# A change to a kernel

A Trainium2 kernel in raw Bass. Each change is traced through the code before it is run; then its result is given, and at the end why.

## The inputs

From the reference program:

~~~python
D_MODEL = 1024
BATCH = 1
SEQ = 256
DEPTH = 2
N_MIXERS = 4
ALPHA = (2 * DEPTH) ** 0.25
BETA = (8 * DEPTH) ** -0.25
LN_EPS = 1e-5
D_FF = 2816
FFN_HALF = 0.5
RET_HEADS = 4
RET_DK = D_MODEL // RET_HEADS
RET_DV = 2 * RET_DK
RET_CHUNK = 128
ROPE_BASE = 10000.0
RET_GN_EPS = 1e-5
S5_WIDTH = D_MODEL
S5_GROUP = 16
S5_GROUPS = S5_WIDTH // S5_GROUP
S5_STATE = 64
S5_CHUNK = 128
S5_DT_MIN = 1e-3
S5_DT_MAX = 1e-1
RW_HEAD = 64
RW_HEADS = D_MODEL // RW_HEAD
RW_DECAY_LORA = 64
RW_AAA_LORA = 64
RW_GATE_LORA = 128
RW_GN_EPS = 64e-5
RW_N_MIX = 6
LRU_WIDTH = D_MODEL
LRU_BLOCKS = 4
LRU_BLOCK = LRU_WIDTH // LRU_BLOCKS
CONV_WIDTH = 4
LRU_C = 8.0
LRU_A_MIN = 0.9
LRU_A_MAX = 0.999
kernel_name = 'hybrid_ret_s5_rwkv7_rglru_trunk'
~~~

The reference program's inputs, by name, type and shape:

~~~text
x: float32 [1, 256, 1024]
ln_g: float32 [2, 3, 1024]
ln_b: float32 [2, 3, 1024]
ffn_w1: float32 [2, 2, 1024, 2816]
ffn_w3: float32 [2, 2, 1024, 2816]
ffn_w2: float32 [2, 2, 2816, 1024]
ret_w_in: float32 [1, 1024, 6144]
ret_w_out: float32 [1, 2048, 1024]
s5_w_in: float32 [1, 1024, 1024]
s5_a_re: float32 [1, 64, 64]
s5_a_im: float32 [1, 64, 64]
s5_b_re: float32 [1, 64, 64, 16]
s5_b_im: float32 [1, 64, 64, 16]
s5_c_re: float32 [1, 64, 16, 64]
s5_c_im: float32 [1, 64, 16, 64]
s5_d: float32 [1, 1024]
s5_log_step: float32 [1, 64]
s5_w_glu: float32 [1, 1024, 1024]
s5_w_out: float32 [1, 1024, 1024]
rw_mu: float32 [0, 6, 1024]
rw_w_r: float32 [0, 1024, 1024]
rw_w_k: float32 [0, 1024, 1024]
rw_w_v: float32 [0, 1024, 1024]
rw_w0: float32 [0, 1024]
rw_w1: float32 [0, 1024, 64]
rw_w2: float32 [0, 64, 1024]
rw_a0: float32 [0, 1024]
rw_a1: float32 [0, 1024, 64]
rw_a2: float32 [0, 64, 1024]
rw_g1: float32 [0, 1024, 128]
rw_g2: float32 [0, 128, 1024]
rw_k_k: float32 [0, 1024]
rw_k_a: float32 [0, 1024]
rw_r_k: float32 [0, 16, 64]
rw_lnx_g: float32 [0, 1024]
rw_lnx_b: float32 [0, 1024]
rw_w_o: float32 [0, 1024, 1024]
lru_w_in: float32 [0, 1024, 2048]
lru_conv_w: float32 [0, 4, 1024]
lru_conv_b: float32 [0, 1024]
lru_w_a: float32 [0, 4, 256, 256]
lru_b_a: float32 [0, 1024]
lru_w_x: float32 [0, 4, 256, 256]
lru_b_x: float32 [0, 1024]
lru_lambda: float32 [0, 1024]
lru_w_out: float32 [0, 1024, 1024]
~~~

## The kernel

This version passes the check below. Parts that the changes do not touch are left out, as marked.

~~~python
from contextlib import ExitStack
import concourse.bass as bass
from concourse import mybir
ALU = mybir.AluOpType
ACT = mybir.ActivationFunctionType
F32 = mybir.dt.float32
F32R = mybir.dt.float32r
P = 128
D = 1024
T = 256
NT = T // P
KD = D // P
DFF = 2816
KF = DFF // P
BLK = 256
NB_FFN = DFF // BLK
HEADS, DK, DV = 4, 256, 512
NB_RET = (2 * HEADS * DK + 2 * HEADS * DV) // 512
ALPHA = 4.0 ** 0.25
LN_EPS = 1e-5
GN_EPS = 1e-5
CH = 2048
RING = 4
PAIRS = 32
NC = T // 2
NPOW = 7
TURN = 6.283185307179586
TURN_PARTS = (6.28125, 1015 / 2 ** 19, -6.516827184555041e-07)
PI_DOWN = 3.1415925
ROUNDER = 12582912.0
CHUNK_FFN = [0, 65, 98, 143]
CHUNK_RET_IN, CHUNK_RET_OUT = 33, 57
CHUNK_S5_IN, CHUNK_GLU, CHUNK_S5_OUT = 131, 135, 139
N_CHUNKS = 176
U_FFN = [0, 24, 35, 48]
U_RET, U_LAST_HEAD, U_S5_IN = 11, 23, 46
_r = _z = 0
def _take(n, split):
    global _r, _z
    at = (_r, _z)
    _r += n
    if split:
        _z += n
    return at
TR_X, TR_FFN = {}, {}
TR_X[0] = _take(4, True)
TR_FFN[0] = _take(NB_FFN, True)
TR_BT = _take(9, False)
TR_X[1] = _take(4, True)
TR_QK = _take(8, False)
TR_HEAD = _take(8, True)
# ... lines 52 to 56 left out
TR_U = _take(2, False)
TR_X[5] = _take(4, True)
TR_FFN[3] = _take(NB_FFN, True)
def n_out_used(n):
    count = 0
    for first, last in ((22, 32), (57, 64), (87, 97), (120, 130), (139, 142), (165, 175)):
        count += max(0, min(n, last - 1) - first + 1)
    return count
def n_u_done(u):
    return u + 1 - (u > U_LAST_HEAD)
def n_sil(u):
    f = max(f for f in range(4) if U_FFN[f] <= u)
    return NB_FFN * f + u - U_FFN[f] + 1
def build(nc, ins, out):
    ctx = ExitStack()
    with ctx:
        def sb(name, shape, dt=F32):
            return ctx.enter_context(nc.sbuf_tensor(name, shape, dt))
        def sem(name):
            return ctx.enter_context(nc.semaphore(name))
# ... lines 77 to 95 left out
        def carve(at, *dims):
            n = 1
            for d in dims:
                n *= d
            v = region[:, at:at + n]
            if len(dims) == 1:
                return v
            if len(dims) == 2:
                v = v.rearrange("p (a b) -> p a b", a=dims[0])
            if len(dims) == 3:
                v = v.rearrange("p (a b c) -> p a b c", a=dims[0], b=dims[1])
            return v
# ... lines 108 to 137 left out
        U = [ctx.enter_context(nc.psum_tensor(f"U{i}", [P, 512], F32)) for i in range(2)]
        TR = [ctx.enter_context(nc.psum_tensor(f"TR{i}", [P, 512], F32)) for i in range(2)]
        A = ctx.enter_context(nc.psum_tensor("A", [P, 2048], F32))
        bank = [A[:, 512 * i:512 * i + 512] for i in range(4)]
        acc = [A[:, 1024 * t:1024 * t + 1024] for t in range(2)]
        bt_dram = nc.dram_tensor("bt_dram", (KD, P, 4 * P), F32).ap()
        ca_dram = nc.dram_tensor("ca_dram", (P, 2, KD, 4 * 16), F32).ap()
        tab_dram = nc.dram_tensor("tab_dram", (KD, P, 2 * 4 * NC), F32).ap()
# ... lines 146 to 179 left out
        y_in, act_gelu, act_hi, act_split = sem("y_in"), sem("act_gelu"), sem("act_hi"), sem("act_split")
        glu_used, glu_done, sig_done = sem("glu_used"), sem("glu_done"), sem("sig_done")
        z_done, z_hi, z_split = sem("z_done"), sem("z_hi"), sem("z_split")
        def gt_part(gt, b, i):
            v = gt[:, 2 * b:2 * b + 2, :] if isinstance(i, int) else gt[:, bass.ds(4 * i + 2 * b, 2), :]
            return v.rearrange("p a n -> p (a n)")
        def by_parity(src, k):
            return src.rearrange("p (k c a) -> p k a c", k=k, a=2)
        def from_parity(gt, k):
            return gt[:, k:k + 2, :].rearrange("p k (c a) -> p k a c", a=2)
# ... lines 190 to 192 left out
            def load(n, i=0, step=0):
                slot = n % RING
                if n >= RING:
                    sp.wait_ge(w_lo, n - RING + 1 + step * i)
                src = ins["wstream"][n] if step == 0 else \
                    ins["wstream"][bass.ds(n + step * i, 1), :, :].rearrange("a p n -> (a p) n")
                sp.dma_start(raw[:, slot, :], src).then_inc(raw_in[slot], 16)
            def loads(first, last):
                turns = (last - first) // RING
                with sp.Fori(0, turns) as i:
                    for k in range(RING):
                        load(first + k, i, RING)
                for n in range(first + turns * RING, last):
                    load(n)
# ... lines 207 to 227 left out
            def load_bt(kt):
                b = kt % 2
                if kt >= 2:
                    sp.wait_ge(bu_done, kt - 1)
                sp.dma_start(bt[:, b].rearrange("p a n -> p (a n)"), bt_dram[kt]).then_inc(bt_in[b], 16)
            def load_tab(kt):
                b = kt % 2
                if kt >= 2:
                    sp.wait_ge(g_im, kt - 1)
                    for m in (3, 2):
                        sp.wait_ge(prod_done[m], kt - 1)
                sp.dma_start(tab[:, b].rearrange("p a n -> p (a n)"), tab_dram[kt]).then_inc(tab_in[b], 16)
            def load_ct(kt):
                b = kt % 2
                if kt >= 2:
                    sp.wait_ge(y_done, kt - 1)
                sp.dma_start(ct[:, b, 0:2, :], ins["s5_c"][kt]).then_inc(ct_in[b], 16)
                for g in range(2):
                    half = slice(64 * g, 64 * g + 64)
                    for ri in range(2):
                        sp.dma_start(ct[half, b, 2 + ri, :].rearrange("p (i g n) -> p i g n", i=4, g=2)[:, :, g, :],
                                     ca_dram[half, ri, kt, :].rearrange("p (i n) -> p i n", i=4))\
                          .then_inc(ct_in[b], 16)
# ... lines 251 to 275 left out
        def _(pe):
            def w_row(n, k, cols):
                at = n % RING
                return [w[:, at, k * cols[1] + cols[0]:k * cols[1] + cols[0] + 512]
                        for w in (w_hi_sb, w_lo_sb)]
            def product(o, a_hi, a_lo, b_hi, b_lo, start, stop, **group):
                pe.matmul(o, a_hi, b_hi, start=start, stop=False, **group)
                pe.matmul(o, a_hi, b_lo, start=False, stop=False, **group)
                return pe.matmul(o, a_lo, b_hi, start=False, stop=stop, **group)
# ... lines 285 to 337 left out
            def begin_tr(r, i=0, dr=0):
                if r >= 2:
                    pe.wait_ge(t_free[r % 2], r // 2 + dr * i)
# ... lines 341 to 353 left out
            def split_x(l, t, h):
                r = TR_X[l][0] + 2 * t + h
                pe.wait_ge(t_free[r % 2], r // 2 + 1)
            def transpose_g(f, b, i=0):
                r = TR_FFN[f][0] + b
                begin_tr(r, i, 1)
                for t in range(NT):
                    pe.wait_ge(u_free[t], U_FFN[f] + b + 1 + 2 * i)
                for j in range(2):
                    for t in range(NT):
                        last = pe.transpose(TR[r % 2][:, 256 * j + P * t:256 * j + P * t + P],
                                            sil[:, t, P * j:P * j + P], ident[:, :])
                last.then_inc(t_done, 1)
# ... lines 367 to 373 left out
                def gt_ready(b):
                    r = TR_FFN[f][0] + b
                    pe.wait_ge(t_free[r % 2], r // 2 + 1)
# ... lines 377 to 411 left out
            def warm_up(n):
                for _ in range(n):
                    pe.matmul(U[1][:, 0:BLK], sil[:, 0, 0:P], sil[:, 0, :], start=True, stop=True)
# ... lines 415 to 417 left out
            def transpose_qk(b, t):
                r = TR_QK[0] + 2 * b + t
                begin_tr(r)
                pe.wait_ge(rot_done, 2 * b + t + 1)
                for m in range(4):
                    last = pe.transpose(TR[r % 2][:, P * m:P * m + P], rot[t][:, m // 2, m % 2, :], ident[:, :])
                last.then_inc(t_done, 1)
            def scores(h):
                if h == 0:
                    for r in (TR_QK[0] + 6, TR_QK[0] + 7):
                        pe.wait_ge(t_free[r % 2], r // 2 + 1)
                else:
                    pe.wait_ge(sc_masked, h)
                for j, cols in ((0, slice(0, 256)), (1, slice(128, 256))):
                    o = bank[0][:, 0:256] if j == 0 else bank[0][:, 256:384]
                    for d in range(2):
                        last = pe.matmul(o, kt_[:, 2 * h + d, P * j:P * j + P], qt[:, 2 * h + d, cols],
                                         start=d == 0, stop=d == 1)
                last.then_inc(sc_done, 1)
            def o_bank(h, t):
                return U[t][:, :] if h == HEADS - 1 else bank[1 + t]
            def attend(h):
                pe.wait_ge(sc_masked, h + 1)
                for t in range(NT):
                    pe.wait_ge(u_free[t], U_RET + 4 + 2 * h + 1)
                if h == HEADS - 1:
                    for t in range(NT):
                        pe.wait_ge(u_free[t], U_LAST_HEAD)
                elif h >= 1:
                    pe.wait_ge(o_read, 2 * h)
                pe.matmul(o_bank(h, 0), s_sb[:, 0, :], v_sb[:, 0, :], start=True, stop=True).then_inc(o_done, 1)
                pe.matmul(o_bank(h, 1), s_sb[:, 1, :], v_sb[:, 0, :], start=True, stop=False)
                pe.matmul(o_bank(h, 1), s_sb[:, 2, :], v_sb[:, 1, :], start=False, stop=True).then_inc(o_done, 1)
            def transpose_head(h):
                for t in range(NT):
                    r = TR_HEAD[0] + 2 * h + t
                    begin_tr(r)
                    pe.wait_ge(og_done, 2 * h + t + 1)
                    for m in range(4):
                        last = pe.transpose(TR[r % 2][:, P * m:P * m + P], og[:, t, P * m:P * m + P], ident[:, :])
                    last.then_inc(t_done, 1)
            for b in range(NB_RET):
                def between_tiles():
                    if 1 <= b <= 4:
                        transpose_qk(b - 1, 1)
                    if b == 5:
                        scores(0)
                    if b >= 6 and b % 2 == 0:
                        attend(b // 2 - 3)
                    if b >= 7 and b % 2 == 1:
                        scores((b - 5) // 2)
                        transpose_head((b - 7) // 2)
# ... lines 470 to 504 left out
            def transpose_u(t):
                r = TR_U[0] + t
                begin_tr(r)
                pe.wait_ge(u_free[t], U_S5_IN + 1)
                for k in range(4):
                    last = pe.transpose(TR[r % 2][:, P * k:P * k + P], gs[:, t, P * k:P * k + P], ident[:, :])
                last.then_inc(t_done, 1)
            def b_u(kt):
                pe.wait_ge(bt_in[kt % 2], 16 * (kt // 2 + 1))
                pe.wait_ge(upad_ready, kt + 1)
                if kt >= 2:
                    pe.wait_ge(bu_read, kt - 1)
                for ri in range(2):
                    for a in range(2):
                        last = pe.matmul(bank[2 * (kt % 2) + ri], bt[:, kt % 2, 2 * a + ri, :],
                                         upad[:, a].rearrange("p q n -> p (q n)"), start=a == 0, stop=a == 1)
                last.then_inc(bu_done, 1)
# ... lines 522 to 545 left out
            def glu(b, kds):
                for kd in kds:
                    n = CHUNK_GLU + 2 * (kd // 4) + b
                    if kd % 4 == 0:
                        pe.wait_ge(w_lo, n + 1)
# ... lines 551 to 562 left out
                    if kd == 3:
                        last.then_inc(glu_used, 1)
            b_u(2)
            for kt in range(KD):
# ... lines 567 to 580 left out
        def _(act):
            def prep(n, i=0, step=0, used=True):
                if n >= N_CHUNKS:
                    return
                slot = n % RING
                act.wait_ge(raw_in[slot], 16 * (n // RING + 1) + 4 * step * i)
                if not used:
                    act.wait_ge(out_used, n_out_used(n - RING))
                act.activation(w_hi_sb[:, slot, :], raw[:, slot, :], ACT.Copy).then_inc(w_hi, 1)
            def split_x(l, t):
                for h in range(2):
                    r = TR_X[l][0] + 2 * t + h
                    act.wait_ge(t_done, r + 1)
                    act.activation(xt_hi[:, 4 * h:4 * h + 4, P * t:P * t + P],
                                   TR[r % 2][:, :].rearrange("p (k n) -> p k n", k=4), ACT.Copy)\
                       .then_inc(t_hi, 1)
            def scale_x(l, t):
                act.activation(x[:, t, :], x[:, t, :], ACT.Copy, scale=ALPHA).then_inc(x_scaled, 1)
            def load_gb(norm):
                if norm > 0:
                    act.wait_ge(x_ready, 4 * norm)
                for j, name in enumerate(("ln_g", "ln_b")):
                    act.dma_start(gb[:, j, :], ins[name][norm:norm + 1, :].to_broadcast([P, D]))\
                       .then_inc(gb_in, 16)
            def open_stage(l, n, norm):
                if l == 0:
                    s5_exp_dt()
                    s5_trig()
                split_x(l, 0)
                if l == 0:
                    for m in range(2):
                        act.wait_ge(start_in[m], 16)
                        act.activation(w_hi_sb[:, m, 0:CH // 2], raw[:, m, 0:CH // 2], ACT.Copy).then_inc(start_hi, 1)
                        act.wait_ge(raw_in[m], 16)
                        act.activation(w_hi_sb[:, m, CH // 2:CH], raw[:, m, CH // 2:CH], ACT.Copy).then_inc(w_hi, 1)
                scale_x(l, 0)
                if l > 0:
                    prep(n + 2, used=False)
                if l == 1:
                    ret_constants()
                split_x(l, 1)
                scale_x(l, 1)
                if l == 0:
                    prep(n + 2)
                prep(n + 3)
                if norm is not None:
                    load_gb(norm)
            def silu_half(u, t, i=0):
                act.wait_ge(u_done[t], n_u_done(u) + 2 * i)
                act.activation(sil[:, t, :], U[t][:, 0:BLK], ACT.Silu).then_inc(sil_done[t], 1)
            def split_g(f, b, i=0):
                r = TR_FFN[f][0] + b
                act.wait_ge(t_done, r + 1 + 2 * i)
                act.activation(gt_part(gt_hi, b, i), TR[r % 2][:, :], ACT.Copy).then_inc(t_hi, 1)
            def ffn(f, l, norm, late=None):
                n, u = CHUNK_FFN[f], U_FFN[f]
                open_stage(l, n, norm)
                silu_half(u, 0)
                with act.Fori(0, (NB_FFN - 1) // 2) as i:
                    for b in (1, 2):
                        silu_half(u + b - 1, 1, i)
                        prep(n + 2 * b + 2, i, 4)
                        prep(n + 2 * b + 3, i, 4)
                        split_g(f, b - 1, i)
                        silu_half(u + b, 0, i)
                n += 2 * NB_FFN
                silu_half(u + NB_FFN - 1, 1)
                prep(n + 2)
                prep(n + 3)
                split_g(f, NB_FFN - 1)
                prep(n + 4, used=False)
                for p in range(4):
                    prep(n + 5 + 2 * p, used=False)
                    prep(n + 6 + 2 * p, used=False)
                    if late:
                        late(p)
            def s5_exp_dt():
                act.wait_ge(small_in, 16)
                act.activation(small[:, 3, :], small[:, 2, :], ACT.Exp).then_inc(p_dt, 1)
            def s5_trig():
                act.wait_ge(p_theta, 1)
                act.activation(small[:, 11, :], small[:, 4, :], ACT.Exp)
                act.activation(small[:, 12, :], small[:, 10, :], ACT.Sin)
                act.activation(small[:, 13, :], small[:, 10, :], ACT.Sin, scale=0.5).then_inc(p_trig, 1)
            def store_bt(p):
                for kt in (2 * p, 2 * p + 1):
                    r, b = TR_BT[0] + kt, kt % 2
                    act.wait_ge(t_done, r + 1)
                    if kt >= 2:
                        act.wait_ge(bt_out_free[b], 16 * (kt // 2))
                    act.activation(bt_out[:, b, :], TR[r % 2][:, :], ACT.Copy).then_inc(t_free[r % 2], 1)
                    act.wait_ge(t_free[r % 2], r // 2 + 1)
                    act.dma_start(bt_dram[kt], bt_out[:, b, :]).then_inc(bt_out_free[b], 16)
                if p < 3:
                    return
                r = TR_BT[0] + KD
                act.wait_ge(t_done, r + 1)
                act.activation(s5_t.rearrange("p k n -> p (k n)"), TR[r % 2][:, 0:16 * KD], ACT.Copy)\
                   .then_inc(t_free[r % 2], 1)
                act.wait_ge(p_ca, 2)
                act.dma_start(ca_dram.rearrange("p a k n -> p (a k n)"),
                              ca.rearrange("p a b n -> p (a b n)")).then_inc(ca_stored, 16)
            def ret_constants():
                for b in range(2):
                    act.wait_ge(bt_out_free[b], 16 * 4)
                act.wait_ge(ca_stored, 16)
                act.wait_ge(t_free[(TR_BT[0] + KD) % 2], (TR_BT[0] + KD) // 2 + 1)
                act.dma_start(cossin.rearrange("p a t n -> p (a t n)"), ins["cossin"]).then_inc(ret_const_in, 16)
                act.dma_start(masks.rearrange("p h a n -> p (h a n)"), ins["masks"]).then_inc(ret_const_in, 16)
            ffn(0, 0, 0, late=store_bt)
            def move_qk(b, t):
                r = TR_QK[0] + 2 * b + t
                act.wait_ge(t_done, r + 1)
                dst = qt if b < 2 else kt_
                j = 4 * (b % 2)
                act.activation(dst[:, j:j + 4, P * t:P * t + P],
                               TR[r % 2][:, :].rearrange("p (k n) -> p k n", k=4), ACT.Copy)\
                   .then_inc(t_free[r % 2], 1)
            def take_vg(b, t):
                if b < 4:
                    return
                h = (b - 4) // 2
                act.wait_ge(u_done[t], n_u_done(U_RET + b))
                if b % 2 == 0:
                    if h >= 1:
                        act.wait_ge(o_done, 2 * h)
                    act.activation(v_sb[:, t, :], U[t][:, :], ACT.Copy).then_inc(u_free[t], 1)
                else:
                    if h >= 1:
                        act.wait_ge(og_done, 2 * (h - 1) + t + 1)
                    act.activation(g_sb[:, t, :], U[t][:, :], ACT.Silu).then_inc(u_free[t], 1)
            def split_head(h):
                for t in range(NT):
                    r = TR_HEAD[0] + 2 * h + t
                    act.wait_ge(t_done, r + 1)
                    act.activation(gt_hi[:, 4 * h:4 * h + 4, P * t:P * t + P],
                                   TR[r % 2][:, :].rearrange("p (k n) -> p k n", k=4), ACT.Copy)\
                       .then_inc(t_hi, 1)
            n = CHUNK_RET_IN
            open_stage(1, n, 1)
            take_vg(0, 0)
            for b in range(1, NB_RET):
                if b <= 4:
                    move_qk(b - 1, 0)
                take_vg(b - 1, 1)
                if b < 5:
                    act.wait_ge(u_done[1], n_u_done(U_RET + b - 1))
                prep(n + 2 * b + 2)
                prep(n + 2 * b + 3)
                if b <= 4:
                    move_qk(b - 1, 1)
                if b >= 7 and b % 2 == 1:
                    split_head((b - 7) // 2)
                take_vg(b, 0)
            take_vg(NB_RET - 1, 1)
            n = CHUNK_RET_OUT
            prep(n + 2)
            prep(n + 3)
            split_head(HEADS - 1)
            for m in range(4, 10):
                prep(n + m, used=False)
            ffn(1, 2, 2)
            ffn(2, 3, 3)
            n = CHUNK_S5_IN
            open_stage(4, n, None)
            for t in range(NT):
                act.wait_ge(u_done[t], n_u_done(U_S5_IN))
                act.activation(gs[:, t, :], U[t][:, :], ACT.Copy).then_inc(u_free[t], 1)
            for t in range(NT):
                r = TR_U[0] + t
                act.wait_ge(t_done, r + 1)
                act.activation(ut[:, 0:4, :].rearrange("p k (a c) -> p k a c", a=2)[:, :, :, 64 * t:64 * t + 64],
                               by_parity(TR[r % 2][:, :], 4), ACT.Copy).then_inc(t_free[r % 2], 1)
            def pad_u(kt):
                if kt == 0:
                    for r in (TR_U[0], TR_U[0] + 1):
                        act.wait_ge(t_free[r % 2], r // 2 + 1)
                    act.wait_ge(zeroed, 1)
                else:
                    if kt == 4:
                        for h in range(2):
                            act.wait_ge(u_free[h], U_S5_IN + 2)
                    act.wait_ge(bu_done, kt)
                for i in range(4):
                    rows = slice(32 * i, 32 * i + 32)
                    last = act.activation(upad[rows, :, i, :], ut[rows, kt, :].rearrange("p (a n) -> p a n", a=2),
                                          ACT.Copy)
                last.then_inc(upad_ready, 1)
            pad_u(0)
            prep(n + 4)
            prep(n + 5)
            for h in range(2):
                act.wait_ge(u_done[h], n_u_done(U_S5_IN + 1))
                act.activation(ut[:, 4 + 2 * h:6 + 2 * h, :].rearrange("p k (a c) -> p k a c", a=2),
                               by_parity(U[h][:, :], 2), ACT.Copy)\
                   .then_inc(u_free[h], 1)
                pad_u(h + 1)
            prep(n + 6)
            prep(n + 7)
            def gelu_y(kt):
                act.wait_ge(y_in, kt + 1)
                act.activation(ut[:, kt, :], sil[:, kt % 2, :], ACT.Gelu_apprx_tanh).then_inc(act_gelu, 1)
                act.wait_ge(act_gelu, kt + 1)
                act.activation(xt_hi[:, kt, :], ut[:, kt, :], ACT.Copy).then_inc(act_hi, 1)
            pad_u(3)
            for kt in range(KD):
                if kt + 4 < KD:
                    pad_u(kt + 4)
                gelu_y(kt)
            act.wait_ge(h_im, KD)
            act.wait_ge(h_re, KD)
            load_gb(4)
            n = CHUNK_GLU + 4
            for b in range(2):
                act.wait_ge(glu_used, b + 1)
                prep(n + b)
            def sigmoid(j):
                act.wait_ge(glu_done, j + 1)
                act.activation(rotin[:, j, :], bank[j], ACT.Sigmoid).then_inc(sig_done, 1)
            def split_z(j):
                act.wait_ge(z_done, j + 1)
                act.activation(from_parity(gt_hi, 2 * j),
                               rotin[:, j, :].rearrange("p (k a c) -> p k a c", k=2, a=2), ACT.Copy)\
                   .then_inc(z_hi, 1)
            for j in range(4):
                sigmoid(j)
                if j == 2:
                    prep(n + 2)
                split_z(j)
            prep(n + 3)
            n = CHUNK_S5_OUT
            for m in range(4, 6):
                prep(n + m, used=False)
            ffn(3, 5, 5)
        @block.vector
        def _(dve):
            chain = [0]
            n_var = [0]
            def link(ins_):
                chain[0] += 1
                ins_.then_inc(dve_chain, 1)
                dve.wait_ge(dve_chain, chain[0])
            def prep(n, i=0, step=0):
                if n >= N_CHUNKS:
                    return
                slot = n % RING
                dve.wait_ge(w_hi, n + 1 + step * i)
                dve.tensor_tensor(w_lo_sb[:, slot, :], raw[:, slot, :], w_hi_sb[:, slot, :].bitcast(F32),
                                  ALU.subtract).then_inc(w_lo, 1)
            def split(dst, hi, r, z, i=0):
                dve.wait_ge(t_hi, z + 1 + 2 * i)
                src = TR[r % 2][:, :]
                if len(dst.shape) == 3:
                    src = src.rearrange("p (k n) -> p k n", k=4)
                dve.tensor_tensor(dst, src, hi.bitcast(F32), ALU.subtract).then_inc(t_free[r % 2], 1)
            def split_x(l, t):
                for h in range(2):
                    r, z = (v + 2 * t + h for v in TR_X[l])
                    split(xt_lo[:, 4 * h:4 * h + 4, P * t:P * t + P],
                          xt_hi[:, 4 * h:4 * h + 4, P * t:P * t + P], r, z)
            halves = [slice(512 * h, 512 * h + 512) for h in range(2)]
            def norm_sum(k, t, h, factor):
                cols = halves[h]
                if h == 0:
                    dve.wait_ge(x_scaled, 2 * k + t + 1)
                dve.wait_ge(acc_done, 4 * k + 2 * t + h + 1)
                link(dve.scalar_tensor_tensor(out=x[:, t, cols], in0=acc[t][:, cols], scalar=factor,
                                              in1=x[:, t, cols], op0=ALU.mult, op1=ALU.add))
                return dve.bn_stats(stats[:, t, 6 * h:6 * h + 6], x[:, t, cols])
            def norm_end(k, t, statistics):
                st = stats[:, t, :]
                link(statistics)
                link(dve.bn_aggr(st[:, 12:14], st[:, 0:12]))
                n_var[0] += 1
                dve.tensor_scalar(st[:, 14:15], st[:, 13:14], LN_EPS, None, ALU.add).then_inc(var_ready, 1)
                dve.wait_ge(gb_in, 32 * (k + 1))
                at = chain[0]
                for cols in halves:
                    chain[0] += 1
                    dve.scalar_tensor_tensor(out=x[:, t, cols], in0=x[:, t, cols], scalar=st[:, 12:13],
                                             in1=gb[:, 0, cols], op0=ALU.subtract, op1=ALU.mult)\
                       .then_inc(dve_chain, 1)
                dve.wait_ge(rstd_ready, n_var[0])
                for h, cols in enumerate(halves):
                    dve.wait_ge(dve_chain, at + h + 1)
                    dve.scalar_tensor_tensor(out=x[:, t, cols], in0=x[:, t, cols], scalar=st[:, 15:16],
                                             in1=gb[:, 1, cols], op0=ALU.mult, op1=ALU.add)\
                       .then_inc(x_ready, 1)
            def norm(k, factor, split_0=None):
                norm_sum(k, 0, 0, factor)
                norm_end(k, 0, norm_sum(k, 0, 1, factor))
                norm_sum(k, 1, 0, factor)
                if split_0:
                    split_0()
                norm_end(k, 1, norm_sum(k, 1, 1, factor))
            def open_stage(l, n, factor, first_read):
                if l > 0:
                    norm(l - 1, factor, split_0=lambda: split_x(l, 0))
                else:
                    split_x(0, 0)
                    for m in range(2):
                        for half, done, lo in ((0, start_hi, start_lo), (1, w_hi, w_lo)):
                            cols = slice(CH // 2 * half, CH // 2 * (half + 1))
                            dve.wait_ge(done, m + 1)
                            dve.tensor_tensor(w_lo_sb[:, m, cols], raw[:, m, cols], w_hi_sb[:, m, cols].bitcast(F32),
                                              ALU.subtract).then_inc(lo, 1)
                split_x(l, 1)
                if l > 0:
                    dve.wait_ge(w_lo, n + 2)
                prep(n + 2)
                first_read()
                prep(n + 3)
            def gate(u, t, i=0):
                dve.wait_ge(sil_done[t], n_sil(u) + 2 * i)
                dve.tensor_tensor(sil[:, t, :], sil[:, t, :], U[t][:, BLK:2 * BLK], ALU.mult)\
                   .then_inc(u_free[t], 1)
            def split_g(f, b, i=0):
                r, z = (v + b for v in TR_FFN[f])
                split(gt_part(gt_lo, b, i), gt_part(gt_hi, b, i), r, z, i)
            def ffn(f, l, factor):
                n, u = CHUNK_FFN[f], U_FFN[f]
                open_stage(l, n, factor, lambda: gate(u, 0))
                with dve.Fori(0, (NB_FFN - 1) // 2) as i:
                    for b in (1, 2):
                        gate(u + b - 1, 1, i)
                        prep(n + 2 * b + 2, i, 4)
                        prep(n + 2 * b + 3, i, 4)
                        split_g(f, b - 1, i)
                        gate(u + b, 0, i)
                n += 2 * NB_FFN
                gate(u + NB_FFN - 1, 1)
                prep(n + 2)
                prep(n + 3)
                split_g(f, NB_FFN - 1)
                for m in range(4, 12):
                    prep(n + m)
            def tt(out_, a, b, op):
                return dve.tensor_tensor(out_, a, b, op)
            are, aim, dt = small[:, 0, :], small[:, 1, :], small[:, 3, :]
            def s5_theta():
                dve.wait_ge(small_in, 16)
                tt(small[:, 18, :], are, are, ALU.mult)
                link(tt(small[:, 19, :], aim, aim, ALU.mult))
                link(tt(small[:, 17, :], small[:, 18, :], small[:, 19, :], ALU.add))
                link(dve.reciprocal(small[:, 17, :], small[:, 17, :]))
                dve.wait_ge(p_dt, 1)
                tt(small[:, 4, :], dt, are, ALU.mult)
                link(tt(small[:, 5, :], dt, aim, ALU.mult))
                link(dve.tensor_scalar(small[:, 6, :], small[:, 5, :], 1.0 / TURN, ROUNDER, ALU.mult, ALU.add))
                link(dve.tensor_scalar(small[:, 7, :], small[:, 6, :], ROUNDER, None, ALU.subtract))
                src = small[:, 5, :]
                for j, part in enumerate(TURN_PARTS):
                    link(dve.scalar_tensor_tensor(out=small[:, 8 + j, :], in0=small[:, 7, :], scalar=-part,
                                                  in1=src, op0=ALU.mult, op1=ALU.add))
                    src = small[:, 8 + j, :]
                dve.tensor_scalar(small[:, 10, :], small[:, 10, :], -PI_DOWN, PI_DOWN, ALU.max, ALU.min)\
                   .then_inc(p_theta, 1)
            dve.memset(sil[:, 0, :], 0.0).then_inc(warm_ready, 1)
            s5_theta()
            ffn(0, 0, 0.5)
            def rotate(b, t):
                if b >= 4:
                    return
                dve.wait_ge(u_done[t], n_u_done(U_RET + b))
                src = U[t][:, :].rearrange("p (h a n) -> p h a n", h=2, a=2)
                cos, sin = (cossin[:, j, t, :].unsqueeze(1).to_broadcast([P, 2, P]) for j in range(2))
                if b == 0 and t == 0:
                    dve.wait_ge(ret_const_in, 32)
                if b or t:
                    dve.wait_ge(rot_done, 2 * b + t)
                dve.tensor_tensor(rtmp[:, 0], src[:, :, 0], cos, ALU.mult)
                dve.tensor_tensor(rtmp[:, 1], src[:, :, 1], sin, ALU.mult)
                dve.tensor_tensor(rtmp[:, 2], src[:, :, 0], sin, ALU.mult)
                dve.tensor_tensor(rtmp[:, 3], src[:, :, 1], cos, ALU.mult).then_inc(u_free[t], 1)
                dve.wait_ge(u_free[t], U_RET + b + 1)
                if b:
                    dve.wait_ge(t_done, TR_QK[0] + 2 * b + t - 1)
                dve.tensor_tensor(rot[t][:, :, 0, :], rtmp[:, 0], rtmp[:, 1], ALU.subtract)
                dve.tensor_tensor(rot[t][:, :, 1, :], rtmp[:, 2], rtmp[:, 3], ALU.add).then_inc(rot_done, 1)
            def mask_scores(h):
                dve.wait_ge(sc_done, h + 1)
                if h >= 1:
                    dve.wait_ge(o_done, 2 * h)
                dve.tensor_tensor(s_sb[:, 0:2, :].rearrange("p a n -> p (a n)"), bank[0][:, 0:256],
                                  masks[:, h].rearrange("p a n -> p (a n)"), ALU.mult)
                dve.tensor_tensor(s_sb[:, 2, :], bank[0][:, 256:384], masks[:, h, 0, :], ALU.mult)\
                   .then_inc(sc_masked, 1)
            def norm_head(h, t):
                o = U[t][:, :] if h == HEADS - 1 else bank[1 + t]
                st = stats[:, t, :]
                dve.wait_ge(o_done, 2 * h + t + 1)
                if h >= 1:
                    dve.wait_ge(t_done, TR_HEAD[0] + 2 * (h - 1) + t + 1)
                link(dve.bn_stats(st[:, 0:6], o))
                link(dve.bn_aggr(st[:, 12:14], st[:, 0:6]))
                n_var[0] += 1
                dve.tensor_scalar(st[:, 14:15], st[:, 13:14], GN_EPS, None, ALU.add).then_inc(var_ready, 1)
                dve.wait_ge(u_free[t], U_RET + 5 + 2 * h + 1)
                read = u_free[t] if h == HEADS - 1 else o_read
                dve.scalar_tensor_tensor(out=og[:, t, :], in0=o, scalar=st[:, 12:13], in1=g_sb[:, t, :],
                                         op0=ALU.subtract, op1=ALU.mult).then_inc(read, 1)
                dve.wait_ge(read, U_LAST_HEAD + 1 if h == HEADS - 1 else 2 * h + t + 1)
                dve.wait_ge(rstd_ready, n_var[0])
                dve.tensor_scalar(og[:, t, :], og[:, t, :], st[:, 15:16], None, ALU.mult).then_inc(og_done, 1)
            def split_head(h):
                for t in range(NT):
                    r, z = (v + 2 * h + t for v in TR_HEAD)
                    split(gt_lo[:, 4 * h:4 * h + 4, P * t:P * t + P],
                          gt_hi[:, 4 * h:4 * h + 4, P * t:P * t + P], r, z)
            n = CHUNK_RET_IN
            open_stage(1, n, 0.5, lambda: rotate(0, 0))
            for b in range(1, NB_RET):
                rotate(b - 1, 1)
                prep(n + 2 * b + 2)
                prep(n + 2 * b + 3)
                if b >= 5 and b % 2 == 1:
                    mask_scores((b - 5) // 2)
                if b >= 7 and b % 2 == 1:
                    split_head((b - 7) // 2)
                if b >= 6 and b % 2 == 0:
                    for t in range(NT):
                        norm_head(b // 2 - 3, t)
                rotate(b, 0)
            n = CHUNK_RET_OUT
            prep(n + 2)
            prep(n + 3)
            for t in range(NT):
                norm_head(HEADS - 1, t)
            split_head(HEADS - 1)
            for m in range(4, 9):
                prep(n + m)
            ffn(1, 2, 1.0)
            ffn(2, 3, 0.5)
            n = CHUNK_S5_IN
            open_stage(4, n, 0.5, lambda: None)
            prep(n + 4)
            prep(n + 5)
            def turn_in(kt):
                cos, nsin = (tab[:, kt % 2, j, :] for j in range(2))
                re, im = bank[2 * (kt % 2)], bank[2 * (kt % 2) + 1]
                dve.wait_ge(tab_in[kt % 2], 16 * (kt // 2 + 1))
                dve.wait_ge(bu_done, kt + 1)
                if kt >= 1:
                    dve.wait_ge(g_im, kt)
                for m, (a, w) in enumerate(((re, cos), (im, nsin), (im, cos), (re, nsin))):
                    last = tt(rotin[:, m, :], a, w, ALU.mult)
                last.then_inc(bu_read, 1)
            def recur(kt):
                dve.wait_ge(bu_read, kt + 1)
                tt(rotin[:, 0, :], rotin[:, 0, :], rotin[:, 1, :], ALU.subtract)
                link(tt(rotin[:, 2, :], rotin[:, 2, :], rotin[:, 3, :], ALU.add))
                for j, (done, used) in enumerate(((g_re, prod_done[3]), (g_im, prod_done[2]))):
                    if kt >= 1:
                        dve.wait_ge(used, kt)
                    for q in range(4):
                        pair, at = 4 * kt + q, slice(NC * q, NC * q + NC)
                        last = dve.tensor_tensor_scan(
                            gs[:, j, at], s5_abar[:, 2, pair:pair + 1].to_broadcast([P, NC]),
                            rotin[:, 2 * j, at], 0.0, ALU.mult, ALU.add)
                    last.then_inc(done, 1)
            def turn_out_re(kt):
                dve.wait_ge(prod_done[1], kt + 1)
                if kt >= 1:
                    dve.wait_ge(y_done, kt)
                tt(h_sb[:, 0, :, 1:NC + 1], *(prod[:, m, :].rearrange("p (q n) -> p q n", q=4) for m in (0, 1)),
                   ALU.add).then_inc(h_re, 1)
            def add_du(kt):
                dve.wait_ge(y_done, kt + 1)
                if kt >= 2:
                    dve.wait_ge(act_gelu, kt - 1)
                dve.scalar_tensor_tensor(out=sil[:, kt % 2, :], in0=ut[:, kt, :], scalar=s5_d[:, kt:kt + 1],
                                         in1=U[kt % 2][:, 0:256], op0=ALU.mult, op1=ALU.add)\
                   .then_inc(y_in, 1)
            def split_act(kt):
                dve.wait_ge(act_hi, kt + 1)
                tt(xt_lo[:, kt, :], ut[:, kt, :], xt_hi[:, kt, :].bitcast(F32), ALU.subtract)\
                    .then_inc(act_split, 1)
            for kt in range(KD):
                turn_in(kt)
                if kt >= 1:
                    turn_out_re(kt - 1)
                recur(kt)
                if kt == KD - 1:
                    prep(n + 6)
                if kt >= 2:
                    add_du(kt - 2)
                if kt >= 3:
                    split_act(kt - 3)
            turn_out_re(KD - 1)
            prep(n + 7)
            for kt in (KD - 2, KD - 1):
                add_du(kt)
                split_act(kt - 1)
            split_act(KD - 1)
            for b in range(2):
                prep(n + 8 + b)
            for j in range(4):
                z = rotin[:, j, :]
                dve.wait_ge(sig_done, j + 1)
                tt(z, ut[:, 2 * j:2 * j + 2, :].rearrange("p k n -> p (k n)"), z, ALU.mult).then_inc(z_done, 1)
                if j == 2:
                    prep(n + 10)
                dve.wait_ge(z_hi, j + 1)
                tt(from_parity(gt_lo, 2 * j), z.rearrange("p (k a c) -> p k a c", k=2, a=2),
                   from_parity(gt_hi, 2 * j).bitcast(F32), ALU.subtract).then_inc(z_split, 1)
            prep(n + 11)
            prep(CHUNK_S5_OUT + 4)
            ffn(3, 5, 1.0)
            norm(5, 0.5)
        @block.gpsimd
        def _(pool):
            def tt(out_, a, b, op):
                return pool.tensor_tensor(out_, a, b, op)
            chain = [0]
            def link(ins_):
                chain[0] += 1
                ins_.then_inc(pool_chain, 1)
                pool.wait_ge(pool_chain, chain[0])
            n_var = [0]
            def prep(n):
                slot = n % RING
                pool.wait_ge(w_hi, n + 1)
                pool.wait_ge(w_lo, n)
                tt(w_lo_sb[:, slot, :], raw[:, slot, :], w_hi_sb[:, slot, :].bitcast(F32), ALU.subtract)\
                    .then_inc(w_lo, 1)
            def rsqrt(norms):
                for _ in range(norms):
                    for t in range(NT):
                        n_var[0] += 1
                        pool.wait_ge(var_ready, n_var[0])
                        tt(stats[:, t, 15:16], stats[:, t, 14:15], minus_half[:, :], ALU.pow)\
                            .then_inc(rstd_ready, 1)
            are, aim = small[:, 0, :], small[:, 1, :]
            def s5_factors():
                s = lambda j: small[:, j, :]
                pool.wait_ge(p_trig, 1)
                mag, sin, sin_half = s(11), s(12), s(13)
                cos, am1, den, t0, t1 = s(14), s(15), s(17), s(18), s(19)
                ar, ai = s5_abar[:, 0, :], s5_abar[:, 1, :]
                link(tt(t0, sin_half, sin_half, ALU.mult))
                link(pool.tensor_scalar(cos, t0, -2.0, 1.0, ALU.mult, ALU.add))
                tt(ai, mag, sin, ALU.mult)
                link(tt(ar, mag, cos, ALU.mult))
                link(pool.tensor_scalar(am1, ar, 1.0, None, ALU.subtract))
                tt(t0, am1, are, ALU.mult)
                link(tt(t1, ai, aim, ALU.mult))
                link(tt(t0, t0, t1, ALU.add))
                link(tt(s(20), t0, den, ALU.mult))
                tt(t0, ai, are, ALU.mult)
                link(tt(t1, am1, aim, ALU.mult))
                link(tt(t0, t0, t1, ALU.subtract))
                link(tt(s(21), t0, den, ALU.mult))
                pool.tensor_copy(s5_pow[:, 0, 0, :], cos)
                link(pool.tensor_scalar(s5_pow[:, 1, 0, :], sin, -1.0, None, ALU.mult))
                for k in range(1, NPOW + 1):
                    c, ns = s5_pow[:, 0, k - 1, :], s5_pow[:, 1, k - 1, :]
                    tt(t0, c, c, ALU.mult)
                    tt(t1, ns, ns, ALU.mult)
                    link(tt(s(22), c, ns, ALU.mult))
                    tt(s5_pow[:, 0, k, :], t0, t1, ALU.subtract)
                    link(tt(s5_pow[:, 1, k, :], s(22), s(22), ALU.add))
                tt(s5_abar[:, 2, :], mag, mag, ALU.mult).then_inc(p_f, 1)
            pool.memset(minus_half[:, :], -0.5)
            pool.memset(unit[:, 0, :], 1.0)
            link(pool.memset(unit[:, 1, :], 0.0))
            link(pool.memset(bz.rearrange("p a b c -> p (a b c)"), 0.0))
            s5_factors()
            pool.wait_ge(p_f, 1)
            pool.wait_ge(b_landed, 48)
            def times(factor, a, put, ops=(ALU.subtract, ALU.add)):
                f_re, f_im = (v.unsqueeze(2).to_broadcast([P, PAIRS, 16]) for v in factor)
                for ri, other in enumerate((1, 0)):
                    tt(bprod[:, 0], f_re, a[:, ri], ALU.mult)
                    link(tt(bprod[:, 1], f_im, a[:, other], ALU.mult))
                    put(ri, bprod[:, 0], bprod[:, 1], ops[ri])
            def put_diagonal(ri, a, b, op):
                for g in range(2):
                    half = slice(64 * g, 64 * g + 64)
                    step = tt(bz[half, ri, :, 16 * g:16 * g + 16], a[half], b[half], op)
                link(step)
            abar = (s5_abar[:, 0, :], s5_abar[:, 1, :])
            times((small[:, 20, :], small[:, 21, :]), b_in,
                  lambda ri, a, b, op: link(tt(bbar[:, ri], a, b, op)))
            times(abar, bbar, put_diagonal)
            for ri in range(2):
                for g in range(2):
                    half = slice(64 * g, 64 * g + 64)
                    step = pool.tensor_copy(bz[half, 2 + ri, :, 16 * g:16 * g + 16], bbar[half, ri])
            step.then_inc(bz_ready, 1)
            pool.wait_ge(bz_ready, 1)
            zeros = unit[:, 1, 0:1].unsqueeze(2).to_broadcast([P, PAIRS, 16])
            tt(c_cmp[:, 1], zeros, c_cmp[:, 1], ALU.subtract).then_inc(p_ca, 1)
            pool.wait_ge(p_ca, 1)
            tt(bprod[:, 0], abar[0].unsqueeze(2).to_broadcast([P, PAIRS, 16]), c_cmp[:, 0], ALU.mult)
            link(tt(bprod[:, 1], abar[1].unsqueeze(2).to_broadcast([P, PAIRS, 16]), c_cmp[:, 1], ALU.mult))
            link(tt(ca[:, 0], bprod[:, 0], bprod[:, 1], ALU.add))
            tt(bprod[:, 0], abar[1].unsqueeze(2).to_broadcast([P, PAIRS, 16]), c_cmp[:, 0], ALU.mult)
            link(tt(bprod[:, 1], abar[0].unsqueeze(2).to_broadcast([P, PAIRS, 16]), c_cmp[:, 1], ALU.mult))
            tt(ca[:, 1], bprod[:, 0], bprod[:, 1], ALU.subtract).then_inc(p_ca, 1)
            prep(CHUNK_RET_IN + 1)
            rsqrt(1 + HEADS)
            prep(CHUNK_FFN[1] + 1)
            rsqrt(1)
            pool.wait_ge(x_ready, 8)
            pool.memset(ct.rearrange("p a b n -> p (a b n)"), 0.0)
            pool.memset(upad.rearrange("p a q n -> p (a q n)"), 0.0)
            pool.memset(h_sb[:, :, :, 0:1], 0.0).then_inc(zeroed, 1)
            per_table = 3 * NPOW
            base = chain[0]
            def build_table(b, i):
                c, ns = (tab[:, b, j, :].rearrange("p (q t) -> p q t", q=4) for j in range(2))
                at = base + per_table * b + 2 * per_table * i
                if not isinstance(i, int):
                    pool.wait_ge(tab_stored[b], 16 * i)
                one, zero = (unit[:, j, :].unsqueeze(2) for j in range(2))
                tt(c[:, :, 0:1], one, one, ALU.mult)
                tt(ns[:, :, 0:1], zero, one, ALU.mult).then_inc(pool_chain, 1)
                for k in range(NPOW):
                    m = 1 << k
                    pairs = slice(4 * b, 4 * b + 4) if isinstance(i, int) else bass.ds(8 * i + 4 * b, 4)
                    pc, pns = (s5_pow[:, j, k + 1, pairs].unsqueeze(2).to_broadcast([P, 4, m]) for j in range(2))
                    tmp = [rotin[:, j, 0:4 * m].rearrange("p (q t) -> p q t", q=4) for j in range(4)]
                    pool.wait_ge(pool_chain, at + 1 + 3 * k)
                    tt(tmp[0], c[:, :, 0:m], pc, ALU.mult)
                    tt(tmp[1], ns[:, :, 0:m], pns, ALU.mult)
                    tt(tmp[2], c[:, :, 0:m], pns, ALU.mult)
                    tt(tmp[3], ns[:, :, 0:m], pc, ALU.mult).then_inc(pool_chain, 1)
                    pool.wait_ge(pool_chain, at + 2 + 3 * k)
                    tt(c[:, :, m:2 * m], tmp[0], tmp[1], ALU.subtract).then_inc(pool_chain, 1)
                    tt(ns[:, :, m:2 * m], tmp[2], tmp[3], ALU.add)\
                        .then_inc(pool_chain if k < NPOW - 1 else tab_built, 1)
            for b in range(2):
                build_table(b, 0)
            prep(CHUNK_FFN[2] + 1)
            rsqrt(1)
            with pool.Fori(1, KD // 2) as i:
                for b in range(2):
                    build_table(b, i)
            prep(CHUNK_S5_IN + 1)
            rsqrt(1)
            def make_tm(kt):
                if kt >= 5:
                    pool.wait_ge(y_done, kt - 4)
                tt(tm[kt % 5].rearrange("p (b n) -> p b n", b=8), s5_t[:, kt, :].unsqueeze(1).to_broadcast([P, 8, 16]),
                   bd_mask.rearrange("p (b n) -> p b n", b=8), ALU.mult).then_inc(tm_ready, 1)
            pool.wait_ge(mask_in, 16)
            pool.wait_ge(tab_built, KD)
            for kt in range(5):
                make_tm(kt)
            for kt in range(KD):
                cos, nsin = (tab[:, kt % 2, j, :] for j in range(2))
                for m, w, j in ((0, cos, 0), (3, nsin, 0), (1, nsin, 1), (2, cos, 1)):
                    if m in (0, 1):
                        pool.wait_ge((g_re, g_im)[j], kt + 1)
                    if kt >= 1:
                        pool.wait_ge((h_re, h_re, h_im, h_im)[m], kt)
                    tt(prod[:, m, :], w, gs[:, j, :], ALU.mult).then_inc(prod_done[m], 1)
                if kt >= 1:
                    pool.wait_ge(y_done, kt)
                if 5 <= kt + 1 < KD:
                    make_tm(kt + 1)
                pool.wait_ge(prod_done[3], kt + 1)
                pool.wait_ge(prod_done[2], kt + 1)
                tt(h_sb[:, 1, :, 1:NC + 1], *(prod[:, m, :].rearrange("p (q n) -> p q n", q=4) for m in (3, 2)),
                   ALU.subtract).then_inc(h_im, 1)
            prep(CHUNK_FFN[3] + 1)
            rsqrt(2)
def _chunks_in(w):
    import numpy as np
    n = w.shape[1] // 512
    a = w.reshape(2, 4, 128, n, 512).transpose(3, 0, 2, 1, 4)
    return np.ascontiguousarray(a).reshape(2 * n, 128, 2048)
def _chunks_out(w):
    import numpy as np
    n = w.shape[0] // 256
    return np.ascontiguousarray(w.reshape(n, 2, 128, 1024).transpose(0, 2, 1, 3)).reshape(n, 128, 2048)
def _interleave(a, b, n):
    import numpy as np
    k = a.shape[0]
    return np.stack([a.reshape(k, -1, n), b.reshape(k, -1, n)], axis=2).reshape(k, -1)
def _lay_out(inp):
    import numpy as np
    f = np.float32
    parts = []
    def ffn(i, j):
        parts.append(_chunks_in(_interleave(inp["ffn_w1"][i, j], inp["ffn_w3"][i, j], 256)))
        parts.append(_chunks_out(inp["ffn_w2"][i, j]))
# ... lines 1268 to 1278 left out
    def states(a):
        a = a.reshape(32, 2, 64, *a.shape[2:])
        return np.ascontiguousarray(np.moveaxis(a, 0, 2)).reshape(128, 32, *a.shape[3:])
# ... lines 1282 to 1309 left out
def kernel(**inputs):
    import numpy as np
    import concourse.bacc as bacc
    from concourse.bass_utils import run_bass_kernel_spmd
    nc = bacc.Bacc("TRN2", target_bir_lowering=False, num_devices=1, dynamic_dma_scratch_size=1024)
    laid = {k: np.ascontiguousarray(v) for k, v in _lay_out({k: np.asarray(v) for k, v in inputs.items()}).items()}
    ins = {k: nc.dram_tensor(f"in_{k}", v.shape, F32, kind="ExternalInput").ap() for k, v in laid.items()}
    out = nc.dram_tensor("out", (T, D), F32, kind="ExternalOutput").ap()
    build(nc, ins, out)
    r = run_bass_kernel_spmd(nc, [{f"in_{k}": v for k, v in laid.items()}], core_ids=[0])
    return r.results[0]["out"].reshape(1, T, D)
~~~

## The check

Each version is built for the chip and then run in the instruction-level simulator with its race detector on. The run must end, and the outputs must be finite and agree with the reference within bounds. A version can fail by a data race, a semaphore race, a deadlock, NaN or inf, wrong values, a read of memory that it has not written, or a refusal by the build. The simulator fills memory that was never written with NaN and refuses most reads of bytes that still belong to an earlier tile.

## Change 1, to the kernel above

~~~diff
--- before.py
+++ after.py
@@ -786,14 +786,16 @@
             for kt in range(KD):
                 if kt + 4 < KD:
                     pad_u(kt + 4)
+                if kt == KD - 1:
+                    act.wait_ge(glu_used, 1)
+                    prep(CHUNK_GLU + 4)
                 gelu_y(kt)
             act.wait_ge(h_im, KD)
             act.wait_ge(h_re, KD)
             load_gb(4)
             n = CHUNK_GLU + 4
-            for b in range(2):
-                act.wait_ge(glu_used, b + 1)
-                prep(n + b)
+            act.wait_ge(glu_used, 2)
+            prep(n + 1)
             def sigmoid(j):
                 act.wait_ge(glu_done, j + 1)
                 act.activation(rotin[:, j, :], bank[j], ACT.Sigmoid).then_inc(sig_done, 1)
@@ -1071,9 +1073,10 @@
             for kt in (KD - 2, KD - 1):
                 add_du(kt)
                 split_act(kt - 1)
+                if kt == KD - 2:
+                    prep(n + 8)
             split_act(KD - 1)
-            for b in range(2):
-                prep(n + 8 + b)
+            prep(n + 9)
             for j in range(4):
                 z = rotin[:, j, :]
                 dve.wait_ge(sig_done, j + 1)
~~~

### Trace

1. Hunks in order.
   - ACT, `gelu_y` loop: at `kt == KD - 1`, adds a wait `glu_used` >= 1 and `prep(CHUNK_GLU + 4)`, that is chunk 139. It touches `raw` and `w_hi_sb` slot 139 % 4 = 3, `raw_in[3]` and `w_hi`.
   - ACT, after the loop: the two-trip `for b` becomes a wait `glu_used` >= 2 and `prep(n + 1)`, chunk 140, slot 0.
   - DVE, final `add_du` loop: at `kt == KD - 2` adds `prep(n + 8)`, with n = 131, so chunk 139. It touches `w_lo_sb` slot 3 and `w_lo`.
   - DVE, after `split_act(KD - 1)`: `prep(n + 9)`, chunk 140, replaces the loop over 139 and 140.

2. Are chunks still converted once each, in order? ACT runs `prep(n + 4)` to `prep(n + 7)` (135 to 138) before the loop, then 139 inside it, 140 after, 141 at `j == 2` (139 + 2), and 142 as `prep(n + 3)`. DVE runs 135 and 136 after `open_stage(4, ...)`, 137 at `kt == KD - 1`, 138 after `turn_out_re(KD - 1)`, then 139, 140, 141 (`n + 10`) and 142 (`n + 11`). Both sequences are unchanged, so `w_hi` reaches 140 exactly at chunk 139 and `w_lo` reaches 140 at chunk 139. Nothing is doubled or dropped.

3. Slot 3 reuse on ACT. Chunk 139 overwrites chunk 135 in `w_hi_sb`. `glu` maps b = 0, kd 0 to 3 to `n = CHUNK_GLU + 2 * (kd // 4) + b` = 135, and `if kd == 3: last.then_inc(glu_used, 1)` fires on that chunk's last matmul. Could an earlier matmul of chunk 135 still be reading? The Trainium skill's TensorE page states that MATMULs start and complete in program order, so the increment follows all of them. The added `act.wait_ge(glu_used, 1)` stands in front of the write. The call order of b = 0 before b = 1 is in left-out lines; the removed `glu_used, b + 1` with `prep(n + b)` used the same correspondence of value to slot.

4. The other reader of `w_hi_sb` slot 3 is DVE's `prep(135)`, which also reads `raw`. For n = 139 the SP load waits `w_lo` >= 139 - 4 + 1 = 136, which DVE's `prep(135)` supplies on completion. ACT then waits `raw_in[3]` >= 16 * (139 // 4 + 1) = 560. The chain covers both `raw` and `w_hi_sb`. A DMA's full increment means its data has landed, and the value 560 is the same as before the move.

5. Slot 3 of `w_lo_sb`: DVE's `prep(139)` waits `w_hi` >= 140. ACT increments to 140 only after its `glu_used` wait, so PE's reads of the old low part are finished. DVE also reads the new high part after that same increment.

6. Could a cycle arise? Take the waits by hand.
   - ACT at kt = 6 runs `gelu_y(6)`, which waits `y_in` >= 7, from DVE `add_du(6)`. In the last DVE loop `add_du(6)` comes first, then `split_act(5)`, which waits `act_hi` >= 6 from `gelu_y(5)`. Then comes the new `prep(139)`.
   - ACT at kt = 7 first waits `glu_used` >= 1, then converts 139, then runs `gelu_y(7)`, which waits `y_in` >= 8.
   - DVE gives `y_in` = 8 in `add_du(7)`, now after its wait on `w_hi` >= 140.
   So ACT and DVE do not block each other directly: DVE needs ACT's prep, and that prep needs only PE and SP. The question moves to whether PE can reach `glu_used` = 1 with `y_in` at 7, `act_hi` at 7 and `act_split` at 6.

7. PE's inputs for b = 0, kd 0 to 3. The weight needs `w_lo` >= 136, met before the scan loop. The operands are `xt_hi` and `xt_lo` blocks 0 to 3. Their splits are `split_act(0)` to `split_act(3)`, issued at DVE kt = 3 to 6 in the main loop, all before the new prep. The banks read by sigmoid were last used by `b_u(6)` and `b_u(7)` and are released at `bu_read` = 8 in `turn_in(7)`, also earlier. The exact waits in `glu` and its call sites are left out; no printed line asks for block 7 before kd = 3. The signature `glu(b, kds)` and the increment inside the kd loop put the increment before kd 4 within a call.

8. If all eight y products stand before `glu` on PE, can they finish? y(7) needs `h_re` and `h_im` at 8. `turn_out_re(7)` is issued on DVE before the last loop and waits `prod_done[1]` >= 8 and `y_done` >= 7. Pool's last `h_im` waits `prod_done` and `y_done` >= 7. The U bank of kt = 7 is freed by `add_du(5)`, so `y_in` >= 6 suffices. DVE issued `add_du(5)` at kt = 7 of its main loop. None of these needs `add_du(7)` or `gelu_y(7)`, so no cycle appears in printed lines. An unseen wait for `act_split` = 8 ahead of kd = 3 would close one; that line cannot be checked.

9. SP: could the load of 139 be held by something after the new waits? Its printed wait is `w_lo` >= 136. The loads printed near it, `load_ct(7)` and `load_tab(7)`, wait `y_done` >= 6, `g_im` >= 6 and `prod_done` >= 6, all reached without `gelu_y(7)`. The order of calls is left out, but these values are met in any case.

10. The second half: ACT waits `glu_used` >= 2 and writes chunk 140 into slot 0, over chunk 136. With a counter that PE alone raises, 2 implies both chunks were consumed. DVE's `prep(140)` waits `w_hi` >= 141. It now follows `split_act(7)` as before, so PE's kd 7 operands precede it. The waits on `h_im`, `h_re` and `load_gb(4)` keep their places; the moved prep does not touch `gb`.

11. New neighbours: on ACT, `prep(139)` writes the weight ring between `gelu_y(6)` and `gelu_y(7)`, which use `ut`, `sil` and `xt_hi`. Chunk 135 was live in the same slot from its prep before the loop until `glu` has read it, so the ring is not lent out there. On DVE, the prep between `split_act(5)` and `add_du(7)` shares no operand with either. Shapes and dtypes are those of every other prep, so no new operand form is introduced. The later users, `prep(141)` and Pool's `prep(144)` with its wait `w_lo` >= 144, see unchanged counts.

12. Weighing: the riskiest access is ACT's early overwrite of `w_hi_sb` slot 3, closed by `act.wait_ge(glu_used, 1)` paired with `if kd == 3: last.then_inc(glu_used, 1)`. The remaining risk is a hang, should an unseen PE line demand block 7 before kd = 3 of b = 0. The printed dependencies are acyclic, and the forecast is that this version passes.

Verdict before the run: it passes the check (chance of passing: 85 in 100).

### Result

The version passed the check.

## Why change 1 passed

A near version deadlocked:

~~~text
DeadlockException: Deadlock detected!
simulate(): machine quiescent with 43 timeline(s) still parked — deadlock:
  core 0 I-3578: parked on SemWait { wait: SyncWait { sync_type: semaphore, id: 179, ant_name: Some("act_split"), wait_mode: sem_ge_imm, wait_value: Some(6), wait_reg: None }, receive_overhead_ns: 29 }
  core 0 I-3596: parked on Device
~~~

From that version to this one:

~~~diff
--- before.py
+++ after.py
@@ -1071,8 +1071,9 @@
             turn_out_re(KD - 1)
             prep(n + 7)
-            prep(n + 8)
             for kt in (KD - 2, KD - 1):
                 add_du(kt)
                 split_act(kt - 1)
+                if kt == KD - 2:
+                    prep(n + 8)
             split_act(KD - 1)
             prep(n + 9)
~~~

The fragile place is where DVE's `prep(n + 8)` (chunk 139) stands. It waits for `w_hi` >= 140, which ACT supplies at kt = 7, behind `gelu_y(6)` on the same in-order queue; `gelu_y(6)` waits for `y_in` >= 7, raised by DVE's `add_du(6)`. The guard `if kt == KD - 2:` puts the prep after `add_du(6)` and `split_act(5)`, so both are issued before DVE waits for `w_hi` >= 140.

The near version had `prep(n + 8)` in front of that loop. DVE waited for `w_hi` 140 before it could issue `add_du(6)`, ACT waited in `gelu_y(6)`, and neither could move: a cycle visible in the printed code. `split_act(5)`, which raises `act_split` to 6, was held behind the same wait. The message shows a wait for `act_split` >= 6 parked, likely PE's in `glu`, whose lines are partly left out. It does not name the ACT and DVE pair.

The deciding rule comes from the code's waits together with the strict FIFO queues of ScalarE and VectorE that the Trainium skill's PSUM page states. The slot overwrite is separately kept right by `act.wait_ge(glu_used, 1)`. Neither version has been run on a chip (not run).

The trace in hindsight. Step 6 decided it: it places `add_du(6)` and `split_act(5)` before the new prep. One clause in it is false: "that prep needs only PE and SP". ACT's `prep(CHUNK_GLU + 4)` also follows `gelu_y(6)`, so it needs `y_in` >= 7 from DVE's `add_du(6)`; the passing order has already issued that. Step 12 ranked the slot 3 overwrite as riskiest, while the near run shows the prep's place on DVE to be where the change breaks.

Steps 3, 7, 8 and 9 rested partly on left-out lines of `glu`, its call sites and the load order. The pass settles step 8's doubt for this build: no unseen wait for `act_split` = 8 before the first `glu_used` blocks the run.

To carry over. When a weight conversion is moved earlier on two engines, check that everything queued before the producer's half can finish without work queued behind the consumer's wait; here `add_du(6)` had to precede DVE's `prep(n + 8)`.
